# A change to a kernel

A Trainium2 kernel in Tile. Each change is traced through the code before it is run; then its result is given, and at the end why.

## The inputs

From the reference program:

~~~python
D_MODEL = 1024
BATCH = 1
SEQ = 256
DEPTH = 2
GRID_W = 64
CTX_LEN = 256
HEAD_DIM = 64
N_SLOTS = D_MODEL // HEAD_DIM
CONV_CH = D_MODEL // 2
CONV_W = 3
NA_HEADS = N_SLOTS // 2
NA_ROWS = 8
NA_COLS = 16
SWA_HEADS = N_SLOTS // 2
SWA_KV_HEADS = max(1, SWA_HEADS // 4)
SWA_WINDOW = 128
BLOCK = 128
DIFF_HEADS = N_SLOTS // 4
D_FF = 256 * math.ceil(8 * D_MODEL / 3 / 256)
N_EXPERTS = 8
TOP_K = 2
D_FF_EXPERT = D_FF // 2
ROPE_THETA = 10000.0
EPS = 1e-6
NEG = -1e30
N_EVEN = (DEPTH + 1) // 2
N_ODD = DEPTH // 2
NA_W = NA_HEADS * HEAD_DIM
EV_Q = 3 * CONV_CH + NA_W
EV_KV = 2 * NA_W
EV_OUT = CONV_CH + NA_W
C_Q = SWA_HEADS * HEAD_DIM
C_KV = SWA_KV_HEADS * HEAD_DIM
D_QK = DIFF_HEADS * 2 * HEAD_DIM
D_V = DIFF_HEADS * 2 * HEAD_DIM
OD_Q = C_Q + D_QK
OD_KV = 2 * C_KV + D_QK + D_V
OD_OUT = C_Q + D_V
NORM_EPS = 1e-6
D_FF_2 = 2816
CONV_CH_2 = 1024
CONV_WIDTH = 31
SSM_D_INNER = 1024
SSM_HEAD_DIM = 64
SSM_HEADS = SSM_D_INNER // SSM_HEAD_DIM
SSM_GROUPS = 2
def setup_inputs(seed=0):
    out = dict(first_inputs(seed))
    for name, value in second_inputs(seed + 1).items():
        if name != "x":
            out[name + "_2"] = value
    return out
def setup_inputs(seed=0):
    import zlib
    import numpy as np
    out = dict(_drawn_inputs(seed))
    spreads = {}
    factors = {'ev_q_g': 8.0,
     'ev_k_g': 8.0,
     'ev_rpb': 8.0,
     'od_cq_g': 8.0,
     'od_ck_g': 8.0,
     'od_sink': 8.0,
     'od_dq_g': 6.592,
     'od_dk_g': 3.808,
     'od_lam_q1': 2.892,
     'od_lam_k2': 4.086,
     'od_subln_g': 3.364,
     'conv_dw_b_2': 2.708,
     'conv_ln_b_2': 5.211,
     'ssm_conv_b_2': 3.173}
    for name, (base, spread) in spreads.items():
        noise = np.random.default_rng([zlib.crc32(name.encode()), seed]).standard_normal(out[name].shape)
        drawn = base * np.exp(spread * noise) if base else spread * noise
        out[name] = jnp.asarray(drawn.astype(out[name].dtype))
    for name, factor in factors.items():
        out[name] = (out[name] * factor).astype(out[name].dtype)
    return out
~~~

## The kernel

This version passes the check below. Parts that the changes do not touch are left out, as marked.

~~~python
import math
from collections import deque
from contextlib import ExitStack, nullcontext
import numpy as np
import concourse.bass as bass
import concourse.tile as tile
from concourse import mybir
from concourse._compat import with_exitstack
F32 = mybir.dt.float32
F32R = mybir.dt.float32r
I32 = mybir.dt.int32
AF = mybir.ActivationFunctionType
OP = mybir.AluOpType
AX = mybir.AxisListType
D = 1024
# ... lines 16 to 18 left out
C_ID, C_TRI, C_AFTER, C_BEFORE, C_IOTA, C_COL, C_TIE = 0, 128, 256, 384, 512, 640, 704
C_N = 768
# ... lines 21 to 27 left out
def shape_constants():
    p = np.arange(128)
    cm = np.zeros((128, C_N), np.float32)
# ... lines 31 to 37 left out
    c0 = np.clip(cq - 8, 0, 48)[:, None]
# ... lines 39 to 43 left out
    pos = np.stack([t // 64, t % 64], -1).astype(np.float32)
# ... lines 45 to 64 left out
class Side:
    def __init__(self, rate):
        self.rate, self.credit, self.tasks, self.posts = rate, 0.0, deque(), deque()
    def post(self, n, f):
        self.posts.append([n, f])
    def step(self):
# ... lines 71 to 81 left out
    def tick(self):
        self.credit += self.rate
        while self.credit >= 1.0:
            self.credit -= 1.0
            if not self.step():
                self.credit = 0.0
    def until(self, done):
        while not done() and self.step():
            pass
    def drain(self):
        while self.step():
            pass
class Prep:
    def __init__(self, net, src, scale, bias=None, name="x", late=False):
        self.net, self.src, self.scale, self.bias, self.name, self.late = net, src, scale, bias, name, late
        self.xs, self.done, self.o, self.rs = {}, set(), None, {}
# ... lines 98 to 100 left out
    def a(self, tt):
        if tt in self.xs or self.late:
            return
        n = self.net
        rs = self.norm(tt)
        x = n.t4([128, 1024], "xs")
        n.nc.vector.tensor_scalar(x, self.src(tt), rs, None, op0=OP.mult)
        self.xs[tt] = x
    def b(self, tt):
        if tt in self.done:
            return
        self.a(tt)
        self.done.add(tt)
        n = self.net
        if self.o is None:
            self.o = n.opnd(self.name)
        ts = slice(tt * 128, (tt + 1) * 128)
        x = self.src(tt) if self.late else self.xs.pop(tt)
# ... lines 119 to 121 left out
    def at(self, k, tt):
        ts = slice(tt * 128, (tt + 1) * 128)
        return self.o[0][:, k, ts], self.o[1][:, k, ts]
class Net:
    def __init__(self, ctx, tc, ins, out, stop=None):
        self.tc, self.nc, self.I, self.out, self.stop = tc, tc.nc, ins, out, stop
        E = ctx.enter_context
        self.cp = E(tc.tile_pool(name="cst", bufs=1))
        self.wr_p = E(tc.tile_pool(name="wr", bufs=3))
        self.wh_p = E(tc.tile_pool(name="wh", bufs=3))
        self.wl_p = E(tc.tile_pool(name="wl", bufs=3))
        self.a8_p = E(tc.tile_pool(name="a8", bufs=12))
        self.t4_p = E(tc.tile_pool(name="t4", bufs=4))
        self.t2_p = E(tc.tile_pool(name="t2", bufs=8))
        self.s_p = E(tc.tile_pool(name="small", bufs=20))
        self.ps_p = E(tc.tile_pool(name="ps", bufs=8, space=bass.MemoryType.PSUM))
# ... lines 138 to 143 stand in the diff
        for e in self.later:
            e[0] -= 1
        while self.later and self.later[0][0] <= 0:
            self.later.popleft()[1]()
        for s in self.sides:
            s.tick()
    def flush(self):
        while self.later:
            self.later.popleft()[1]()
    def a8(self, shape, dt, name):
        return self.a8_p.tile(shape, dt, name=name, tag="a8")
    def t4(self, shape, name, dt=F32):
        return self.t4_p.tile(shape, dt, name=name, tag="t4")
    def t2(self, shape, name, dt=F32):
        return self.t2_p.tile(shape, dt, name=name, tag="t2")
    def sm(self, n, name, dt=F32):
        tag, bufs = ("s8", 20) if n <= 8 else ("s32", 8)
        return self.s_p.tile([128, n], dt, name=name, tag=tag, bufs=bufs)
    def ps(self, shape, name):
        return self.ps_p.tile(shape, F32, name=name, tag="ps")
    def mm(self, out, lhsT, rhs, start=True, stop=True):
        self.nc.tensor.matmul(out, lhsT, rhs, start=start, stop=stop)
    def tr(self, out, in_):
        self.nc.tensor.transpose(out, in_, self.ident)
    def mm3(self, out, a, b, start, stop):
        self.mm(out, a[0], b[0], start, False)
        self.mm(out, a[0], b[1], False, False)
        self.mm(out, a[1], b[0], False, stop)
    def mm3s(self, out, a, b):
        ps = ((a[0], b[0]), (a[0], b[1]), (a[1], b[0]))
        return [lambda i=i, x=x, y=y: self.mm(out, x, y, i == 0, i == 2) for i, (x, y) in enumerate(ps)]
    def copy(self, out, in_, scale=1.0):
        self.nc.scalar.activation(out, in_, AF.Copy, scale=scale)
    def split(self, h, l, src):
        self.nc.scalar.activation(h, src, AF.Copy)
        self.split_op = self.nc.vector.tensor_sub(l, src, h.bitcast(F32))
    def split_scaled(self, h, l, src, scale):
        self.nc.scalar.activation(h, src, AF.Copy, scale=scale)
        self.split_op = self.nc.vector.scalar_tensor_tensor(l, src, scale, h.bitcast(F32), op0=OP.mult, op1=OP.subtract)
    def pin(self, **n):
        for kind, k in n.items():
            got = self.pinned[kind][:k]
            while len(got) < k:
# ... lines 187 to 192 stand in the diff
            return self.pinned[kind][i - 3][:, 0:shape[1] * shape[2]].rearrange("p (k c) -> p k c", k=shape[1])
        pool = {"r": self.wr_p, "h": self.wh_p, "l": self.wl_p}[kind]
        return pool.tile(shape, dt, name="w" + kind, tag="w")
    def unit(self, parts, kt, big=False):
        cols = sum(n for _, n in parts)
        raw = self.a8([128, kt, cols], F32, "wbr") if big else self.wtile("r", [128, kt, cols], F32)
        o = 0
        for ap, n in parts:
# ... lines 201 to 210 stand in the diff
                self.split(h[:, ks], l[:, ks], raw[:, ks])
        return h, l
    def wunit(self, parts, kt):
        return self.halves(self.unit(parts, kt))
    def wunits(self, parts, nk=8, step=4):
        return [self.wunit(parts(k * 128, min(k + step, nk) * 128), min(step, nk - k)) for k in range(0, nk, step)]
    def rsqrt(self, ss, n, scale, ss0=None):
        v = self.nc.vector
        x = self.sm(n, "rx")
        if ss0 is None:
            v.tensor_scalar(x, ss, scale, EPS, op0=OP.mult, op1=OP.add)
        else:
            x0 = self.sm(1, "rx0")
            v.tensor_scalar(x0, ss0, scale, EPS, op0=OP.mult, op1=OP.add)
            v.tensor_scalar(x, ss, scale, x0, op0=OP.mult, op1=OP.add)
        i = self.sm(n, "ri", I32)
        v.tensor_scalar(i, x.bitcast(I32), 1, None, op0=OP.logical_shift_right)
        y = self.sm(n, "ry")
# ... lines 229 to 231 left out
        else:
            x2 = self.sm(1, "rx2")
            v.tensor_scalar(x2, x, -0.5, None, op0=OP.mult)
            x = x2
        t = self.sm(n, "rt")
        for _ in range(3):
# ... lines 238 to 244 left out
    def sumsq(self, src, ss=None):
        ss = self.sm(1, "ssq") if ss is None else ss
        scr = self.t2([128, 512], "scr")
        self.nc.scalar.activation(scr[:, :src.free_size()], src, AF.Square, accum_out=ss)
        return ss
    def rms(self, halves, scale=1.0 / D):
        a, b = [self.sumsq(x) for x in halves]
        return self.rsqrt(b, 1, scale, a)
    def consts(self):
        nc, I = self.nc, self.I
        self.cm = self.cp.tile([128, C_N], F32, name="cm")
        nc.sync.dma_start(self.cm[:, 0:128], I["k_cm"][:, 0:128])
        self.ident = self.cm[:, C_ID:C_ID + 128]
# ... lines 258 to 272 left out
        nc, I = self.nc, self.I
        o = 0
        for name, sel, n in rows:
# ... lines 276 to 298 left out
    def v(self, name, sel, k, n=1):
# ... lines 300 to 305 left out
        for k0 in range(0, nk, per):
            kn = min(per, nk - k0)
            p = self.ps([128, kn, nt], "tp")
# ... lines 309 to 329 left out
    def block(self, out, lhs, tt, us, cs=slice(None), ks=None, first=True, last=True):
        step = us[0][0].shape[1]
# ... lines 332 to 337 left out
    def swiglu(self, lhs, nff, w1, w2, ntt, done, enter=None, lead=1, tail=2, pre=None, rs=None):
# ... lines 339 to 341 left out
        acc, hid, hh, w2u, pairs = {}, {}, {}, {}, {}
        def units(i):
            c0, n = chunks[i]
            return self.wunits(lambda r0, r1: w1(r0, r1, c0, n))
        def first(i, tt, us):
            n = chunks[i][1]
            p = self.ps([128, 2 * n], "gu")
            self.block(p, lhs, tt, us)
            g = self.t2([128, n], "sg")
            if rs is None:
                nc.scalar.activation(g, p[:, 0:n], AF.Silu)
                nc.vector.tensor_mul(g, g, p[:, n:2 * n])
            else:
                nc.scalar.activation(g, p[:, 0:n], AF.Silu, scale=rs[tt])
                nc.vector.scalar_tensor_tensor(g, p[:, n:2 * n], rs[tt], g, op0=OP.mult, op1=OP.mult)
            hid[i, tt] = g
        def turn(i):
            kt = chunks[i][1] // 128
            tp = self.ps([128, kt, ntt * 128], "ht")
            for tt in range(ntt):
                g = hid.pop((i, tt))
                for k in range(kt):
                    self.tr(tp[:, k, tt * 128:(tt + 1) * 128], g[:, k * 128:(k + 1) * 128])
            if ntt == 2:
                if i // 2 not in pairs:
                    pairs[i // 2] = self.a8([128, 2, 2, 2, 256], F32R, "hid")
                h, l = (pairs[i // 2][:, i % 2, j, 0:kt] for j in range(2))
            else:
                h, l = (self.t2([128, kt, 128], "hh", F32R) for j in range(2))
            self.split(h, l, tp)
            hh[i] = (h, l)
        def second(i, tt):
            c0, n = chunks[i]
            kt = n // 128
            if i not in w2u:
                w2u[i] = self.wunit([(w2[c0:c0 + n, :], 1024)], kt)
            h, l = hh[i]
            ts = slice(tt * 128, (tt + 1) * 128)
            for half in range(2):
                if i == 0:
                    acc[tt, half] = self.ps([128, 512], "acc")
                cs = slice(half * 512, half * 512 + 512)
                for k in range(kt):
                    self.mm3(acc[tt, half], (h[:, k, ts], l[:, k, ts]), (w2u[i][0][:, k, cs], w2u[i][1][:, k, cs]),
                             c0 + k == 0, c0 // 128 + k == nkt - 1)
                if c0 + n == nff:
                    done(tt, half, acc[tt, half])
            self.tick()
# ... lines 390 to 393 left out
        for tt in range(ntt):
# ... lines 395 to 413 left out
        for tt in range(1, ntt):
            for i in range(max(0, n_ - tail), n_):
                second(i, tt)
    def silu_c(self):
        nc, I = self.nc, self.I
# ... lines 419 to 423 left out
        self.sc = self.cp.tile([128, 8, 2], F32, name="sc")
# ... lines 425 to 428 left out
    def ada_raw(self, c, big=True):
        raw = []
# ... lines 431 to 436 left out
    def ada_rows(self, raw, between=lambda: None, hold=None):
# ... lines 438 to 533 left out
        ss = self.sm(nh * len(ps), "hss")
# ... lines 535 to 538 left out
        rs = self.rsqrt(ss, nh * len(ps), 1.0 / 64)
# ... lines 540 to 544 left out
    def layer0(self):
        nc, I = self.nc, self.I
        V = nc.vector
# ... lines 548 to 550 left out
        raw = {0: self.ada_raw(0, False)}
        xs = []
        for tt in range(4):
# ... lines 554 to 560 left out
        raw[2] = self.ada_raw(2)
        ur = [self.unit(parts(0)(0, 512), 4)]
        rows = [self.rows_in(VEC_ROWS[0], vr[:, 0])]
        raw[1] = self.ada_raw(1)
        raw[3] = self.ada_raw(3)
# ... lines 566 to 568 left out
        xT = [self.a8([128, 4, 512], F32, "xT%d" % i) for i in range(2)]
# ... lines 570 to 600 left out
        r0 = self.ada_rows(raw[0])
        for tt in range(2):
# ... lines 603 to 617 left out
        acc = self.a8([128, 2, 512], F32, "adacc")
# ... lines 619 to 621 left out
        def first(tt):
            p0[tt] = self.ps([128, 384], "pj")
            self.block(p0[tt], lhs, tt, us, last=False)
        first(0)
        first(1)
        for tt in range(4):
# ... lines 628 to 651 left out
                u.S = net.ps([128, 512], "S")
# ... lines 653 to 671 left out
                u.S = net.ps([128, 2, 256], "S")
# ... lines 673 to 719 left out
                def turn():
                    tp = net.ps([128, 4, 128], "ynt")
                    for qt in range(4):
                        net.tr(tp[:, qt], y[:, 2 * qt:2 * qt + 2, :])
                    net.split(yT[1][0][:, f], yT[1][1][:, f], tp.rearrange("p a b -> p (a b)"))
# ... lines 725 to 743 left out
                def turn(g=g, t0=t0, ns=ns):
                    tp = self.ps([128, 2, 256], "qkt")
                    for i, n in enumerate(ns):
                        for j in range(2):
                            self.tr(tp[:, j, i * 128:(i + 1) * 128], n[:, 2 * j:2 * j + 2, :])
                    ts = slice(t0 * 128, t0 * 128 + 256)
                    self.split_scaled(g.q[0][:, ts], g.q[1][:, ts], tp[:, 0], qg)
                    self.split_scaled(g.k[0][:, ts], g.k[1][:, ts], tp[:, 1], kg)
                    if t0:
                        att.tasks.append(g.run())
                        if g.f == 0:
                            ada.tasks.append(self.ada_cols(0, 2, 3, (0, 1), "g1", True))
                            ada.tasks.append(self.ada_cols(0, 3, 5, (0, 1)))
# ... lines 757 to 783 left out
        att.drain()
# ... lines 785 to 792 left out
        nc.vector.tensor_scalar(self.ones_r, self.ident, 0.0, 1.0, op0=OP.mult, op1=OP.add)
# ... lines 794 to 800 left out
        for half in range(2):
# ... lines 802 to 817 left out
        ada.drain()
# ... lines 819 to 827 left out
        nc, I = self.nc, self.I
        V = nc.vector
        w1, w3, w2 = I["ffn_w1"][0], I["ffn_w3"][0], I["ffn_w2"][0]
        acc = [self.a8([128, 2, 1024], F32, "facc%d" % s) for s in range(2)]
# ... lines 832 to 837 left out
        hid, g2 = {}, []
# ... lines 839 to 885 left out
                    p = self.ps([128, 512], "o0")
# ... lines 887 to 921 left out
        nc, I = self.nc, self.I
        V = nc.vector
# ... lines 924 to 932 left out
        sink, lam, two, sg = keep[:, 0:8], keep[:, 8:9], keep[:, 9:11], keep[:, 11:12]
# ... lines 934 to 940 left out
        V.tensor_scalar(lam, lam, LAM_INIT, None, op0=OP.add)
# ... lines 942 to 955 left out
    def layer1(self, nxt):
        nc, I = self.nc, self.I
        V = nc.vector
        net = self
        self.sides = []
        od, rt, sink, lam, sg = self.tab1
# ... lines 962 to 964 left out
        def rope(n, i, ni, tt, perm=False):
# ... lines 966 to 982 left out
        big = self.a8([128, 2048], F32, "swa")
# ... lines 984 to 990 left out
        for t0 in (0, 2):
# ... lines 992 to 1003 left out
            def turn(ns=ns, t0=t0):
                tp = self.ps([128, 2, 128], "ckt")
                for i in range(2):
                    self.tr(tp[:, i], ns[i])
                self.copy(ck[:, t0 * 128:t0 * 128 + 256], tp.rearrange("p a b -> p (a b)"),
                          self.v("od_ck_g", "h", 0) if t0 else 1.0)
            self.defer(4, turn)
        us = self.wunits(lambda r0, r1: [(w[r0:r1, 0:512], 512)])
        for tt in range(2):
# ... lines 1013 to 1016 left out
            def turn(n=n, tt=tt):
                tp = self.ps([128, 4, 128], "cqt")
                for f in range(4):
                    self.tr(tp[:, f], n[:, 2 * f:2 * f + 2, :])
                self.copy(cq[:, :, tt * 128:(tt + 1) * 128], tp)
                att.tasks.append(swa_run(tt))
# ... lines 1023 to 1029 left out
                u.S = net.ps([128, 512], "S")
# ... lines 1031 to 1049 left out
        def swa_run(qt):
# ... lines 1051 to 1061 left out
            def turn():
                tp = self.ps([128, 4, 128], "yct")
                for f in range(4):
                    self.tr(tp[:, f], y[:, 2 * f:2 * f + 2])
                self.split(yT[0][:, 0:4, qs], yT[1][:, 0:4, qs], tp)
                self.ready.add(("swa", qt))
# ... lines 1068 to 1077 left out
                    s = net.ps([128, 512], "S")
# ... lines 1079 to 1094 left out
        class Group:
# ... lines 1096 to 1104 left out
            def run(g):
# ... lines 1106 to 1109 left out
                ss = net.sm(2, "yss")
# ... lines 1111 to 1114 left out
                def turn():
                    tp = net.ps([128, 256], "ydt")
                    for qt in range(2):
                        net.tr(tp[:, qt * 128:(qt + 1) * 128], y[:, qt])
                    net.split_scaled(yT[0][:, 4 + h], yT[1][:, 4 + h], tp, sg)
                    net.ready.add(("diff", h))
                att.post(3, turn)
                yield
        for h in range(4):
            g = Group(h)
            us = self.wunits(lambda r0, r1: [(w[r0:r1, c + h * 128:c + h * 128 + 128], 128) for c in (512, 1280, 1792)])
            for t0 in (2, 0):
# ... lines 1127 to 1139 left out
                def turn(g=g, t0=t0, ns=ns, nh=nh):
                    tp = self.ps([128, nh // 2, 256], "dqt")
                    for i, n in enumerate(ns):
                        for j in range(nh // 2):
                            self.tr(tp[:, j, i * 128:(i + 1) * 128], n[:, 2 * j:2 * j + 2, :])
                    if t0:
                        self.copy(g.k[:, 256:512], tp[:, 0], self.v("od_dk_g", "h", 0))
                    else:
                        self.copy(g.q, tp[:, 0])
                        self.copy(g.k[:, 0:256], tp[:, 1])
                        att.tasks.append(g.run())
# ... lines 1151 to 1153 left out
        mo = self.moe_start()
        att.rate = 1.5
        ada.drain()
        def gates():
# ... lines 1158 to 1160 left out
        us, ps = {}, {}
# ... lines 1162 to 1167 left out
        for r in range(2):
            for half in range(2):
                raw = self.unit([(wo[r * 512:r * 512 + 512, half * 512:half * 512 + 512], 512)], 4)
# ... lines 1171 to 1180 left out
        att.drain()
        self.flush()
        self.sides = []
        for tt in range(2):
            for half in range(2):
                cs = slice(half * 512, half * 512 + 512)
                self.block(ps[tt, half], lambda k, t: tuple(o[:, k, t * 128:(t + 1) * 128] for o in yT), tt, us[half],
                           ks=[(1, 3)], first=False)
                y = self.t2([128, 512], "yg")
                V.tensor_mul(y, ps[tt, half], mo["g1"][:, cs])
                last = V.tensor_add(self.h[:, tt, cs], self.h[:, tt, cs], y)
        if self.stop != "h1m":
            with self.tc.issue_after(last.ins):
                mo["norm"](0)
            mo["norm"](1)
            mo["choose"]()
        if self.stop == "h1m":
            return
        self.moe(mo, nxt if self.stop != "h1f" else None)
    def moe_start(self):
        nc = self.nc
        V = nc.vector
        mo = {}
        rw = self.cp.tile([128, 8, 8], F32, name="rw")
        nc.scalar.dma_start(rw, self.I["moe_router"][0].rearrange("(k p) e -> p k e", p=128))
        sc, sh = self.ms(1, 0, 1)
        def shift():
            t = self.t4([128, 8, 128], "shb")
            for k in range(8):
                self.copy(t[:, k], self.ones, sh(k))
            p = self.ps([128, 8], "rb")
            for k in range(8):
                self.mm(p, t[:, k], rw[:, k], k == 0, k == 7)
            mo["rb"] = self.cp.tile([128, 8], F32, name="rb")
            self.nc.vector.tensor_copy(mo["rb"], p)
        def norm(tt):
            if "xh" not in mo:
                mo["xh"] = self.a8([128, 2, 1024], F32R, "mxh")
# ... lines 1219 to 1255 stand in the diff
                                    lg[:, i, :, None].to_broadcast([128, 8, 8]), op=op)
            V.tensor_mul(eq.rearrange("p i a b -> p i (a b)"), eq.rearrange("p i a b -> p i (a b)"),
# ... lines 1258 to 1267 stand in the diff
        nc, I, tc = self.nc, self.I, self.tc
        V = nc.vector
        g2 = mo["g2"]
        sc, sh = self.ms(1, 0, 1)
        xh, xl = mo["xh"], mo["xl"]
        gates, mask, pos, lg, rank = (mo[n] for n in ("gates", "mask", "pos", "lg", "rank"))
        def weigh():
            s0 = self.sm(16, "s0").rearrange("p (i e) -> p i e", i=2)
            s1 = self.sm(16, "s1").rearrange("p (i e) -> p i e", i=2)
            V.tensor_scalar(s0, rank, 0.0, None, op0=OP.is_equal)
            V.tensor_scalar(s1, rank, 1.0, None, op0=OP.is_equal)
            vv = self.sm(8, "topv")
            scr = self.sm(8, "tscr")
            for i in range(2):
                V.tensor_tensor_reduce(scr, s0[:, i], lg[:, i], 1.0, 0.0, OP.mult, OP.add, vv[:, i:i + 1])
                V.tensor_tensor_reduce(scr, s1[:, i], lg[:, i], 1.0, 0.0, OP.mult, OP.add, vv[:, 2 + i:3 + i])
            V.tensor_sub(vv[:, 4:6], vv[:, 2:4], vv[:, 0:2])
            nc.scalar.activation(vv[:, 4:6], vv[:, 4:6], AF.Exp)
            V.tensor_scalar(vv[:, 6:8], vv[:, 4:6], 1.0, None, op0=OP.add)
            V.reciprocal(vv[:, 0:2], vv[:, 6:8])
            V.tensor_mul(vv[:, 2:4], vv[:, 4:6], vv[:, 0:2])
            for i in range(2):
                V.tensor_scalar(s0[:, i], s0[:, i], vv[:, i:i + 1], None, op0=OP.mult)
                V.scalar_tensor_tensor(gates[:, i], s1[:, i], vv[:, 2 + i:3 + i], s0[:, i], op0=OP.mult, op1=OP.add)
        before = self.cm[:, C_BEFORE:C_BEFORE + 128]
        p = self.ps([128, 3, 8], "pos")
        self.mm(p[:, 0], before, mask[:, 0])
        self.mm(p[:, 1], before, mask[:, 1], True, False)
# ... lines 1296 to 1344 stand in the diff
            P[pair] = (gT, ST, gs)
            for k in range(8):
                p = self.ps([128, 256], "mgp")
                n = 0
                for x in (xh, xl):
                    for i in range(2):
                        self.mm(p, x[:, i, k * 128:(k + 1) * 128], S[:, i], n == 0, n == 3)
                        n += 1
                a = self.t2([128, 256], "am")
                nc.scalar.activation(a, p, AF.Identity, scale=sc(k), bias=sh(k))
                self.split(gT[0][:, k], gT[1][:, k], a)
                yield
            for j in range(2):
                e = 2 * pair + j
                p = self.ps([128, 256], "stp")
                for i in range(2):
                    self.tr(p[:, i * 128:(i + 1) * 128], S[:, i, j * 128:(j + 1) * 128].bitcast(F32))
                self.copy(ST[:, j], p)
                pg = self.ps([128, 1], "gsp")
                for i in range(2):
# ... lines 1365 to 1370 stand in the diff
                n = 0
                for j in range(2):
                    for x in (oh, ol):
                        self.mm(p, ST[:, j, i * 128:(i + 1) * 128], x[:, j, half * 512:half * 512 + 512], n == 0, n == 3)
                        n += 1
                return p
            def put(i, half, p):
                cs = slice(half * 512, half * 512 + 512)
                y = self.t2([128, 512], "ymo")
                V.tensor_mul(y, p, g2[:, cs])
                V.tensor_add(self.h[:, i, cs], self.h[:, i, cs], y)
            if nxt is not None and pair == 3:
                ps = [product(i, half) for i in range(2) for half in range(2)]
                for half in range(2):
                    put(0, half, ps[half])
                nxt.b(0)
                with self.tc.issue_after(self.split_op.ins):
                    for half in range(2):
                        put(1, half, ps[2 + half])
                return
            for i in range(2):
# ... lines 1392 to 1425 stand in the diff
        V = self.nc.vector
        rs = self.rsqrt(ss[1], 1, 1.0 / D, ss[0])
        if half_scale != 1.0:
            V.tensor_scalar(rs, rs, half_scale, None, op0=OP.mult)
        for half in range(2):
            cs = slice(half * 512, half * 512 + 512)
            y = self.t2([128, 512], "py")
            V.scalar_tensor_tensor(y, ps[half], rs, g[:, cs], op0=OP.mult, op1=OP.mult)
            V.tensor_add(self.h[:, i, cs], self.h[:, i, cs], y)
            if out is not None:
                (self.nc.scalar if half else self.nc.sync).dma_start(out[i * 128:(i + 1) * 128, cs], self.h[:, i, cs])
    def gain_row(self, l, n):
        g = self.t4([128, 1024], "grow")
# ... lines 1439 to 1442 left out
    def finish(self, l, gn, scale, nxt):
        g = self.gain_row(l, gn)
        got, ss = {}, {}
        def done(tt, half, p):
            got[tt, half] = p
            ss[tt, half] = self.sumsq(p)
            if half:
                self.post_norm([got[tt, 0], got[tt, 1]], [ss[tt, 0], ss[tt, 1]], tt, g, scale,
                               self.out[0] if nxt is None else None)
                if nxt is not None:
                    nxt.a(tt)
        return done
    def half_ffn(self, l, j, x, nxt):
        w1, w2 = self.I["ffn_w1_2"][l, j], self.I["ffn_w2_2"][l, j]
        self.swiglu(x.at, 2816, lambda r0, r1, c0, n: [(w1[r0:r1, c0:c0 + n], n), (w1[r0:r1, 2816 + c0:2816 + c0 + n], n)],
                    w2, 2, self.finish(l, (1, 5)[j], 0.5, nxt), x.b, 2, 4, rs=x.rs)
    def ssm(self, x, nxt):
        nc, I = self.nc, self.I
        V = nc.vector
# ... lines 1462 to 1493 left out
        def taps_pe(f):
# ... lines 1495 to 1502 left out
            nxt = diags(0)
            yield
            for j0 in range(0, 31, 4):
                dh = nxt
                if j0 + 4 < 31:
                    nxt = diags(j0 + 4)
# ... lines 1509 to 1540 left out
        self.pin(h=1,l=1)
        us = [glu_units(0), glu_units(1)]
        gl = [[], []]
        for tt in range(2):
# ... lines 1545 to 1547 left out
        self.pin(h=0, l=0)
# ... lines 1549 to 1560 left out
        for tt in range(2):
# ... lines 1562 to 1564 left out
        for tt in range(2):
            V.scalar_tensor_tensor(dt3[:, tt], p[:, tt], x.rs[tt], pr[:, 0:16], op0=OP.mult, op1=OP.add)
        mxz = self.sm(32, "mxz")
        V.tensor_scalar(mxz, dt, 0.0, None, op0=OP.max)
# ... lines 1569 to 1572 left out
        V.tensor_scalar(s, ab, 2.0, None, op0=OP.add)
# ... lines 1574 to 1589 left out
        after = self.cm[:, C_AFTER:C_AFTER + 128]
# ... lines 1591 to 1596 left out
        xT = self.a8([128, 8, 256], F32, "xsT")
# ... lines 1598 to 1618 left out
        def state():
# ... lines 1620 to 1642 left out
            for g in range(2):
                sp = self.ps([128, 512], "stp")
# ... lines 1645 to 1664 left out
        class Quad:
# ... lines 1666 to 1686 left out
            def pv(u):
                c, g, hq = u.c, u.g, u.hq
                cs = slice(c * 128, c * 128 + 128)
# ... lines 1690 to 1734 left out
        ssd.drain()
        pconv.drain()
        for tt in range(2):
# ... lines 1738 to 1777 left out
        for half in range(2):
# ... lines 1779 to 1782 left out
        conv.drain()
        self.sides = []
        done = self.finish(0, 3, 1.0, nxt)
        self.pin(h=1,l=1)
        us = [self.wunits(lambda r0, r1: [(wo[r0:r1, half * 512:half * 512 + 512], 512)]) for half in range(2)]
        for tt in range(2):
            for half in range(2):
                self.block(po[tt, half], lambda k, t: tuple(o[:, k, t * 128:(t + 1) * 128] for o in ya), tt, us[half],
                           first=False)
                done(tt, half, po[tt, half])
    def dilated(self, x, nxt):
        nc, I = self.nc, self.I
        V = nc.vector
# ... lines 1796 to 1800 left out
        class Unit:
# ... lines 1802 to 1809 left out
                    s = net.ps([128, len(gs) * n], "S")
# ... lines 1811 to 1829 left out
            def pv(u):
                g, h, qt = u.g, u.h, u.qt
                nt = 3 * (qt + 1)
                for j in range(nt):
                    b, kt = j // (qt + 1), j % (qt + 1)
# ... lines 1835 to 1886 left out
        att.drain()
        self.sides = []
        done = self.finish(1, 3, 1.0, nxt)
        wo = I["attn_w_o_2"][0]
        us = [self.wunit([(wo[:, half * 512:half * 512 + 512], 512)], 4) for half in range(2)]
        for tt in range(2):
# ... lines 1893 to 1898 left out
    def run(self):
# ... lines 1900 to 1913 left out
        for name, f, nx in steps:
            n = None if nx is None or stop == name else self.prep_h(*nx)
            self.pin(r=1,h=2,l=2)
# ... lines 1917 to 1920 left out
_INS = ['x', 'c', 'ctx', 'c_ctx', 'ada_w', 'ada_b', 'norm1_g', 'norm2_g', 'ev_w_in', 'ev_conv_w', 'ev_q_g', 'ev_k_g',
        'ev_rpb', 'ev_w_out', 'ffn_w1', 'ffn_w3', 'ffn_w2', 'od_w_in', 'od_cq_g', 'od_ck_g', 'od_sink', 'od_dq_g',
        'od_dk_g', 'od_lam_q1', 'od_lam_k1', 'od_lam_q2', 'od_lam_k2', 'od_subln_g', 'od_w_out', 'moe_router',
        'moe_w1', 'moe_w3', 'moe_w2', 'norm_g_2', 'ffn_w1_2', 'ffn_w2_2', 'hyb_w_in_2', 'conv_dw_w_2', 'conv_dw_b_2',
        'conv_ln_g_2', 'conv_ln_b_2', 'ssm_conv_w_2', 'ssm_conv_b_2', 'ssm_dt_bias_2', 'ssm_a_log_2', 'ssm_d_2',
        'ssm_norm_g_2', 'hyb_w_out_2', 'attn_w_qkv_2', 'attn_w_o_2']
def build(inputs, stop=None):
    import concourse.bacc as bacc
    nc = bacc.Bacc("TRN2", target_bir_lowering=False, num_devices=1)
    arrays, args = {}, {}
# ... lines 1931 to 1938 stand in the diff
    out = nc.dram_tensor("out_0_dram", (1, 256, 1024), F32, kind="ExternalOutput").ap()
    with tile.TileContext(nc) as tc:
        with ExitStack() as ctx:
            Net(ctx, tc, args, out, stop).run()
    return nc, arrays
def kernel(**inputs):
    from concourse.bass_utils import run_bass_kernel_spmd
    nc, arrays = build(inputs)
    r = run_bass_kernel_spmd(nc, [arrays], core_ids=[0])
    return r.results[0]["out_0_dram"]
~~~

## The check

Each version is built for the chip and then run in the instruction-level simulator with its race detector on. The run must end, and the outputs must be finite and agree with the reference within bounds. A version can fail by a data race, a semaphore race, a deadlock, NaN or inf, wrong values, a read of memory that it has not written, or a refusal by the build. The simulator fills memory that was never written with NaN and refuses most reads of bytes that still belong to an earlier tile. Tile gives a tile its slot at its first write; tiles of one tag take their slots in the order in which the code first writes them, while other ready work may be reordered; a deadlock over slots is found when the kernel is built.

## Change 1, to the kernel above

~~~diff
--- before.py
+++ after.py
@@ -138,6 +138,7 @@
         self.sides, self.later, self.ready = [], deque(), set()
         self.guard = None
         self.pinned, self.count = {"r": [], "h": [], "l": []}, {"r": 0, "h": 0, "l": 0}
+        self.only = {}
     def defer(self, n, f):
         self.later.append([n, f])
     def tick(self):
@@ -187,6 +188,9 @@
                 got.append(self.a8([128, 2048], F32 if kind == "r" else F32R, "wx" + kind))
             self.pinned[kind] = got
     def wtile(self, kind, shape, dt):
+        if self.only.get(kind):
+            self.only[kind].append(self.only[kind].pop(0))
+            return self.only[kind][-1][:, 0:shape[1] * shape[2]].rearrange("p (k c) -> p k c", k=shape[1])
         i = self.count[kind] % (3 + len(self.pinned[kind]))
         self.count[kind] += 1
         if i >= 3:
@@ -201,10 +205,10 @@
             self.nc.sync.dma_start(raw[:, :, o:o + n], ap.rearrange("(k p) c -> p k c", p=128))
             o += n
         return raw
-    def halves(self, raw):
+    def halves(self, raw, width=1024):
         kt, cols = raw.shape[1:]
         h, l = [self.wtile(x, [128, kt, cols], F32R) for x in "hl"]
-        step = max(1, 1024 // cols)
+        step = max(1, width // cols)
         for k in range(0, kt, step):
             ks = slice(k, min(k + step, kt))
             with self.tc.issue_after(self.guard.ins) if self.guard else nullcontext():
@@ -1219,37 +1223,41 @@
                 mo["xl"] = self.a8([128, 2, 1024], F32R, "mxl")
                 mo["xT"] = self.a8([128, 8, 256], F32, "mxT")
                 mo["ss"] = self.sm(4, "mss").rearrange("p (a b) -> p a b", a=2)
+                mo["p"] = {}
                 route = self.cp.tile([128, 5, 2, 8], F32, name="route")
                 for i, name in enumerate(("gates", "mask", "pos", "lg", "rank")):
                     mo[name] = route[:, i]
             h, xT = self.h[:, tt], mo["xT"]
+            ps = []
             for k0 in range(0, 8, 4):
                 p = self.ps([128, 4, 128], "mtp")
                 for k in range(4):
                     self.tr(p[:, k], h[:, (k0 + k) * 128:(k0 + k + 1) * 128])
+                ps.append(p)
+            for half in range(2):
+                self.sumsq(h[:, half * 512:half * 512 + 512], mo["ss"][:, half, tt:tt + 1])
+            for k0, p in ((0, ps[0]), (4, ps[1])):
                 for k in range(4):
                     dst = xT[:, k0 + k, tt * 128:(tt + 1) * 128]
                     if k % 2:
                         V.tensor_scalar(dst, p[:, k], sc(k0 + k), None, op0=OP.mult)
                     else:
                         self.copy(dst, p[:, k], sc(k0 + k))
-            for half in range(2):
-                self.sumsq(h[:, half * 512:half * 512 + 512], mo["ss"][:, half, tt:tt + 1])
+                if tt and not k0:
+                    ss = mo["ss"]
+                    V.tensor_add(ss[:, 0], ss[:, 0], ss[:, 1])
+                    mo["rs"] = self.rsqrt(ss[:, 0], 2, 1.0 / D)
+        def logits(tt):
+            p = mo["p"][tt] = self.ps([128, 8], "rl")
+            for k in range(8):
+                self.mm(p, mo["xT"][:, k, tt * 128:(tt + 1) * 128], rw[:, k], k == 0, k == 7)
         def choose():
-            p = self.ps([8, 256], "rl")
-            for k in range(8):
-                self.mm(p, rw[:, k], mo["xT"][:, k], k == 0, k == 7)
-            ss = mo["ss"]
-            V.tensor_add(ss[:, 0], ss[:, 0], ss[:, 1])
-            rs = mo["rs"] = self.rsqrt(ss[:, 0], 2, 1.0 / D)
-            lr = self.t2([8, 256], "lr")
-            V.tensor_copy(lr, p)
-            p = self.ps([128, 2, 8], "rlt")
             for i in range(2):
-                nc.tensor.transpose(p[:, i], lr[:, i * 128:(i + 1) * 128], self.ident[0:8, 0:8])
+                logits(i)
+            p, rs = mo["p"], mo["rs"]
             lg, gt, eq = mo["lg"], self.t2([128, 2, 8, 8], "gt"), self.t2([128, 2, 8, 8], "eq")
             for i in range(2):
-                V.scalar_tensor_tensor(lg[:, i], p[:, i], rs[:, i:i + 1], mo["rb"], op0=OP.mult, op1=OP.add)
+                V.scalar_tensor_tensor(lg[:, i], p[i], rs[:, i:i + 1], mo["rb"], op0=OP.mult, op1=OP.add)
             for t, op in ((gt, OP.is_gt), (eq, OP.is_equal)):
                 for i in range(2):
                     V.tensor_tensor(t[:, i], lg[:, i, None, :].to_broadcast([128, 8, 8]),
@@ -1258,10 +1266,7 @@
                          self.cm[:, None, C_TIE:C_TIE + 64].to_broadcast([128, 2, 64]))
             V.tensor_add(gt, gt, eq)
             V.tensor_reduce(mo["rank"], gt, AX.X, OP.add)
-            op = V.tensor_scalar(mo["mask"], mo["rank"], 1.5, None, op0=OP.is_lt)
-            with self.tc.issue_after(op.ins):
-                for i in range(2):
-                    self.split_scaled(mo["xh"][:, i], mo["xl"][:, i], self.h[:, i], rs[:, i:i + 1])
+            mo["chosen"] = V.tensor_scalar(mo["mask"], mo["rank"], 1.5, None, op0=OP.is_lt)
         mo.update(norm=norm, choose=choose, rw=rw, shift=shift)
         return mo
     def moe(self, mo, nxt):
@@ -1296,49 +1301,74 @@
         self.mm(p[:, 1], self.ones, mask[:, 0], False, True)
         self.mm(p[:, 2], self.ones, mask[:, 0], True, False)
         self.mm(p[:, 2], self.ones, mask[:, 1], False, True)
+        def halve(i, after):
+            with tc.issue_after(after.ins):
+                self.split_scaled(xh[:, i], xl[:, i], self.h[:, i], mo["rs"][:, i:i + 1])
+        halve(0, mo["chosen"])
         V.tensor_copy(pos, p[:, 0:2])
         cnt = self.sm(1, "cnt")
         V.tensor_reduce(cnt, p[:, 2], AX.X, OP.max)
         cnti = self.cp.tile([128, 1], I32, name="cnti")
-        last = V.tensor_copy(cnti, cnt)
-        raws = [self.unit(self.moe_w1(0, u * 512, u * 512 + 512, 0, 256), 4, big=True) for u in range(2)]
+        V.tensor_copy(cnti, cnt)
         rv = nc.values_load(cnti[0:1, 0:1], min_val=0, max_val=256)
-        with tc.If(rv > 128):
+        seq = self.moe_seq()
+        raws = [self.moe_raw(key, True) for key in seq[:2]] + [self.moe_raw(key) for key in seq[2:5]]
+        S0, op = self.moe_pick(0, 0, pos, mask, self.t4([128, 2, 256], "S0", F32R))
+        halve(1, op)
+        with tc.issue_after(self.split_op.ins):
+            ready = [self.halves(raw, 2048) for raw in raws[:3]]
+        with tc.If(rv > 128, preferred_fallthrough_block=False):
             weigh()
-            self.moe_pass(1, xh, xl, gates, mask, pos, sc, sh, g2)
-        self.pin(r=1,h=0,l=0)
-        def pre():
-            weigh()
-            return [self.halves(raw) for raw in raws]
-        self.moe_pass(0, xh, xl, gates, mask, pos, sc, sh, g2, pre, nxt)
+            self.only = {kind: [self.a8([128, 2048], F32 if kind == "r" else F32R, "ov" + kind)] for kind in "rhl"}
+            self.moe_pass(1, xh, xl, gates, mask, pos, sc, sh, g2, [], 1)
+            self.only = {}
+        tc.no_sync_barrier()
+        self.pin(r=1, h=1, l=1)
+        self.moe_pass(0, xh, xl, gates, mask, pos, sc, sh, g2, ready, 1, raws[3:], S0, weigh, nxt)
         self.pin(r=0, h=0, l=0)
-    def moe_w1(self, e, r0, r1, c0, n):
-        return [(self.I[w][0][e][r0:r1, c0:c0 + n], n) for w in ("moe_w1", "moe_w3")]
-    def moe_pass(self, sp, xh, xl, gates, mask, pos, sc, sh, g2, pre=None, nxt=None):
-        nc, I = self.nc, self.I
+    def moe_seq(self):
+        items = [(e, i) for e in range(8) for i in range(6)]
+        seq = []
+        for n in range(len(items) + 2):
+            if n < len(items):
+                seq += [items[n] + (u,) for u in range(2 if items[n][1] < 5 else 1)]
+            if n >= 2:
+                seq.append(items[n - 2] + (2,))
+        return seq
+    def moe_raw(self, key, big=False):
+        e, i, u = key
+        shape = [128, 2 if i < 5 else 1, 1024] if u == 2 else [128, 4, 512] if i < 5 else [128, 8, 256]
+        raw = self.a8(shape, F32, "wbr") if big else self.wtile("r", shape, F32)
+        src = self.I["k_w2"][e, i] if u == 2 else self.I["k_w13"][e, 2 * i + u]
+        self.nc.sync.dma_start(raw, src[:, 0:shape[1] * shape[2]].rearrange("p (k c) -> p k c", k=shape[1]))
+        return raw
+    def moe_pick(self, sp, pair, pos, mask, S=None):
+        V = self.nc.vector
+        S = self.t2([128, 2, 256], "S1h", F32R) if S is None else S
+        for i in range(2):
+            for j in range(2):
+                e = 2 * pair + j
+                pp = pos[:, i, e:e + 1]
+                if sp:
+                    pp2 = self.sm(1, "pp2")
+                    V.tensor_scalar(pp2, pp, -128.0, None, op0=OP.add)
+                    pp = pp2
+                op = V.tensor_scalar(S[:, i, j * 128:(j + 1) * 128], self.cm[:, C_IOTA:C_IOTA + 128], pp,
+                                     mask[:, i, e:e + 1], op0=OP.is_equal, op1=OP.mult)
+        return S, op
+    def moe_pass(self, sp, xh, xl, gates, mask, pos, sc, sh, g2, ready, more, raws=(), S0=None, weigh=None, nxt=None):
+        nc = self.nc
         V = nc.vector
-        w2 = I["moe_w2"][0]
-        iota = self.cm[:, C_IOTA:C_IOTA + 128]
         side = Side(1.0)
         self.sides = [side]
-        P = {}
+        P, gathered = {}, set()
         if sp:
             gT0 = self.opnd("mg")
             o0 = [self.a8([128, 2, 1024], F32R, "mo%d" % i) for i in range(2)]
-        q = {}
-        def gather(pair):
-            S = self.t2([128, 2, 256], "S1h", F32R)
-            for i in range(2):
-                for j in range(2):
-                    e = 2 * pair + j
-                    pp = pos[:, i, e:e + 1]
-                    if sp:
-                        pp2 = self.sm(1, "pp2")
-                        V.tensor_scalar(pp2, pp, -128.0, None, op0=OP.add)
-                        pp = pp2
-                    q["sel"] = V.tensor_scalar(S[:, i, j * 128:(j + 1) * 128], iota, pp, mask[:, i, e:e + 1],
-                                               op0=OP.is_equal, op1=OP.mult)
-            yield
+        def gather(pair, S=None):
+            if S is None:
+                S = self.moe_pick(sp, pair, pos, mask)[0]
+                yield
             gT = gT0 if sp else self.opnd("mg")
             ST = self.t2([128, 2, 256], "ST", F32R)
             gs = self.sm(2, "gslot")
@@ -1365,6 +1395,7 @@
                     self.mm(pg, S[:, i, j * 128:(j + 1) * 128].bitcast(F32), gates[:, i, e:e + 1], i == 0, i == 1)
                 V.tensor_copy(gs[:, j:j + 1], pg)
                 yield
+            gathered.add(pair)
         def scatter(pair, ST, oh, ol):
             def product(i, half):
                 p = self.ps([128, 512], "msc")
@@ -1392,34 +1423,86 @@
                 for half in range(2):
                     put(i, half, product(i, half))
                     yield
-        g = gather(0)
+        seq, raws = deque(self.moe_seq()), deque(raws)
+        for _ in ready:
+            seq.popleft()
+        ready, acc, hid, hh, o = deque(ready), {}, {}, {}, {}
+        def split_next():
+            if seq:
+                key = seq.popleft()
+                ready.append(self.halves(raws.popleft() if raws else self.moe_raw(key), 2048))
+        def first(e, i):
+            pair, j = divmod(e, 2)
+            gT = P[pair][0]
+            n = 256 if i < 5 else 128
+            p = self.ps([128, 2 * n], "gu")
+            k = 0
+            while k < 8:
+                h, l = ready.popleft()
+                for q in range(h.shape[1]):
+                    self.mm3(p, [x[:, k, j * 128:(j + 1) * 128] for x in gT], (h[:, q], l[:, q]), k == 0, k == 7)
+                    k += 1
+                if k == 8:
+                    g = self.t2([128, n], "sg")
+                    nc.scalar.activation(g, p[:, 0:n], AF.Silu)
+                    V.tensor_mul(g, g, p[:, n:2 * n])
+                    hid[e, i] = g
+                split_next()
+                self.tick()
+        def turn(e, i):
+            g = hid.pop((e, i))
+            kt = 2 if i < 5 else 1
+            tp = self.ps([128, kt, 128], "ht")
+            for k in range(kt):
+                self.tr(tp[:, k], g[:, k * 128:(k + 1) * 128])
+            x = self.t2([128, 2, kt, 128], "hh", F32R)
+            self.split(x[:, 0], x[:, 1], tp)
+            hh[e, i] = x
+        def second(e, i):
+            pair, j = divmod(e, 2)
+            x = hh.pop((e, i))
+            h, l = ready.popleft()
+            for half in range(2):
+                if i == 0:
+                    acc[half] = self.ps([128, 512], "acc")
+                cs = slice(half * 512, half * 512 + 512)
+                for k in range(h.shape[1]):
+                    self.mm3(acc[half], (x[:, 0, k], x[:, 1, k]), (h[:, k, cs], l[:, k, cs]), i == 0 and k == 0, i == 5)
+                if i == 5:
+                    if j == 0 and half == 0:
+                        o[pair] = o0 if sp else [self.a8([128, 2, 1024], F32R, "mo%d" % q) for q in range(2)]
+                    gs = P[pair][2]
+                    self.split_scaled(o[pair][0][:, j, cs], o[pair][1][:, j, cs], acc.pop(half), gs[:, j:j + 1])
+            split_next()
+            self.tick()
+            if i == 5 and j == 1:
+                side.tasks.append(scatter(pair, P.pop(pair)[1], *o.pop(pair)))
+        g = gather(0, S0)
+        if S0 is None:
+            next(g)
         next(g)
-        if pre:
-            with self.tc.issue_after(q["sel"].ins):
-                pre = pre()
-        for _ in range(8):
+        if weigh:
+            weigh()
+        for _ in range(7):
             next(g)
         side.tasks.append(g)
-        for pair in range(4):
-            gT, ST, gs = P.pop(pair)
-            o = o0 if sp else []
-            for j in range(2):
-                e = 2 * pair + j
-                if j == 1 and pair < 3 and not sp:
-                    side.tasks.append(gather(pair + 1))
-                def done(tt, half, p):
-                    cs = slice(half * 512, half * 512 + 512)
-                    if not o:
-                        o.extend(self.a8([128, 2, 1024], F32R, "mo%d" % i) for i in range(2))
-                    self.split_scaled(o[0][:, j, cs], o[1][:, j, cs], p, gs[:, j:j + 1])
-                self.swiglu(lambda k, tt: tuple(o[:, k, j * 128:(j + 1) * 128] for o in gT), 1408,
-                            lambda r0, r1, c0, n: self.moe_w1(e, r0, r1, c0, n), w2[e], 1, done, pre=pre)
-                pre = None
-            side.drain()
-            side.tasks.append(scatter(pair, ST, *o))
-            if sp and pair < 3:
-                side.tasks.append(gather(pair + 1))
-                side.drain()
+        for _ in range(more):
+            split_next()
+        items = [(e, i) for e in range(8) for i in range(6)]
+        for n in range(len(items) + 2):
+            if n < len(items):
+                e, i = items[n]
+                if i == 0 and e % 2 == 0 and e:
+                    if sp:
+                        side.tasks.append(gather(e // 2))
+                    side.until(lambda: e // 2 in gathered)
+                if i == 0 and e % 2 and e < 7 and not sp:
+                    side.tasks.append(gather(e // 2 + 1))
+                first(e, i)
+            if 0 < n <= len(items):
+                turn(*items[n - 1])
+            if n >= 2:
+                second(*items[n - 2])
         side.drain()
         self.sides = []
     def post_norm(self, ps, ss, i, g, half_scale, out=None):
@@ -1931,8 +2014,17 @@
     consts = dict(zip(("k_cm", "k_od", "k_dl"), shape_constants()))
     col = np.arange(64)
     rel = np.clip(col[None, :] - col[:, None] + 15, 0, 30)
+    w13 = np.stack([np.asarray(inputs[w])[0] for w in ("moe_w1", "moe_w3")], 2).reshape(8, 8, 128, 2, 1408)
+    k13 = np.zeros((8, 11, 128, 2048), np.float32)
+    w13, k13[:, 10] = w13.transpose(0, 2, 1, 3, 4), w13[..., 1280:].transpose(0, 2, 1, 3, 4).reshape(8, 128, 2048)
+    for i in range(10):
+        k13[:, i] = w13[:, :, i % 2 * 4:i % 2 * 4 + 4, :, i // 2 * 256:i // 2 * 256 + 256].reshape(8, 128, 2048)
+    consts["k_w13"] = k13
+    k2 = np.zeros((8, 12, 128, 1024), np.float32)
+    k2[:, 0:11] = np.asarray(inputs["moe_w2"])[0].reshape(8, 11, 128, 1024)
+    consts["k_w2"] = k2.reshape(8, 6, 2, 128, 1024).transpose(0, 1, 3, 2, 4).reshape(8, 6, 128, 2048)
     consts["k_rpb"] = np.asarray(inputs["ev_rpb"])[0][:, 4:11][:, :, rel].transpose(0, 2, 1, 3)
-    for name in [n for n in _INS if n != "ev_rpb"] + list(consts):
+    for name in [n for n in _INS if n not in ("ev_rpb", "moe_w1", "moe_w2", "moe_w3")] + list(consts):
         a = np.ascontiguousarray(inputs[name] if name in inputs else consts[name])
         arrays[f"in_{name}_dram"] = a
         args[name] = nc.dram_tensor(f"in_{name}_dram", a.shape, mybir.dt.from_np(a.dtype), kind="ExternalInput").ap()
~~~

### Trace

1. Hunks in order.
- `self.only` is added; `wtile` rotates over `self.only[kind]` when it is set; `halves` gains `width`.
- `norm`: both `mtp` tiles are transposed first, `sumsq` moves ahead of the copies, `rsqrt` moves into `norm(1)`.
- `logits`/`choose`: one `[128, 8]` PSUM tile per token tile; the split into `xh`, `xl` leaves `choose`.
- `moe`: `halve`, five raw loads, `S0` in tag `t4`, three `halves` before the `If`, three `ov` tiles of tag `a8` inside it, `no_sync_barrier`, `pin(r=1, h=1, l=1)`.
- `moe_seq`, `moe_raw`, `moe_pick`: new; `gather` takes `S`, fills `gathered`.
- `moe_pass`: one pipelined loop of `first`, `turn`, `second` replaces `swiglu`.
- `build`: `k_w13`, `k_w2` replace the three expert weights.

2. Host layout. The stack has shape `[8, 1024, 2, 1408]`, reshaped to `[e, k, p, 2, c]`. The right side of the tuple assignment uses the old `w13`, so `k13[:, 10]` is `[e, p, 8, 2, 128]` = 2048 columns. Rows `i < 10` hold 4 k-tiles × 2 × 256 = 2048. `moe_raw` reads `k_w13[e, 2 * i + u]`: `i = 4, u = 1` gives 9, `i = 5, u = 0` gives 10. Each k-slice holds w1 then w3, matching `p[:, 0:n]` and `p[:, n:2 * n]`. `k_w2[e, 5]` holds block 10 in columns 0:1024, which is what shape `[128, 1, 1024]` reads. The layout agrees.

3. `norm`. Does `rsqrt` see all four sums? It is traced at `tt = 1, k0 = 0`, after both `sumsq` calls of `tt = 1` and all of `norm(0)`. `ss[:, 0] += ss[:, 1]` runs once. ScalarE and VectorE copy from one `mtp` tile as before; the Trainium skill, "PSUM — Partial Sum Buffer", states that two engines reading one bank and quadrant collide, and Tile serialises such a pair within a tensor.

4. `logits`. `lhsT` is `[128, 128]`, `rw[:, k]` is `[128, 8]`, both F32; the output has tokens on partitions, the layout the old transpose gave. Each tile has its own bank, started by `k == 0`.

5. `halve`. `xh[:, 0]`, `xl[:, 0]` are written by `halve(0, ...)`, index 1 by `halve(1, op)`, both before the `If`; the first readers are the `mgp` matmuls. `mo["rs"]` is read only before the `If`.

6. Unit order. `seq` runs (0,0,0), (0,0,1), (0,1,0), (0,1,1), (0,2,0), (0,2,1), (0,0,2), and so on. The loop consumes `first(items[n])` then `second(items[n - 2])`, the same order. `first` with `i < 5` pops two units of 4 k-tiles, with `i = 5` one unit of 8. In pass 0 `seq` drops 3 keys and `raws[3:]` are keys 3 and 4. In `second`, `i == 5` has one k, so `stop` falls on the last `mm3`. `acc` for expert e+1 opens at n = 6e+8, after `acc.pop` at n = 6e+7.

7. Pass 1 with one fixed tile per kind. `ready = []`, `more = 1`: one unit is split, popped, its matmuls traced, then `split_next()` overwrites the same tile. Each write is traced after the reads of the former content, so Tile orders it. `scatter(0)` is queued at n = 13 and `o0` is next written at n = 19, well over four ticks later. `gather(1)` is queued at n = 12, after `first(1, 5)` at n = 11 last read `gT0`.

8. Pass 0 depth of the `h` ring. `pin(r=1,h=2,l=2)` in `run` belongs to the later steps as printed; nothing printed pins before `layer1`. Units U0 to U2 then take the three pool slots, allocated outside the `If` and read after it; pass 1 never asks the `wh`, `wl`, `wr` pools, by the early return in `wtile`. After `pin(h=1)` the index is `count % 4`. The extra `split_next()` allocates U3 while U0 to U2 are unread. If `count % 4` is not 3 there, U3 is a pool tile waiting for U0's slot.

9. Does that wait close a cycle? U3's split runs on ScalarE and VectorE. U0's readers need `gT`, whose splits are all traced before it (`next(g)` eight times). They do not need U3. In general unit n+4 is traced right after the matmuls of unit n. Worst phase, pinned index landing on U6: U3, U4, U5 wait for U0, U1, U2. U4 is traced after U0's matmuls but needs U1's; those need only `gT` and the PSUM tile `gu`. U5 is traced after the `Silu` of item (0,0) and needs U2's matmuls, which need a free bank. No cycle appears. In steady state three of any four consecutive units are pool tiles, so each waits on a unit already consumed in program order. The pinned tile is rewritten by unit n+4 after unit n's reads are traced.

10. Raw ring. Keys 2, 3, 4 hold the three `wr` slots; key 2 is split before the `If`, keys 3 and 4 at the first two `split_next()` calls. Later raws are split at once.

11. Tag `a8`, 12 slots, inside the `If`. Live, `self.h` apart: `xh`, `xl`, `gT0` (taken as 2; `opnd` is left out), `o0` 2, `ov` 3: nine. The two `wbr` tiles are released after their splits before the `If`, where formerly they stayed live across it. The count rises from 8 to 9. `mxT` ends at `logits`. Where `self.h` and `g2` live is left out.

12. Tag `a8` in pass 0. Live at the peak, `self.h` apart: pinned 3, `xh`, `xl`, two `gT` pairs, one `o` pair: eleven, against nine before. `o[pair]` opens at n = 12·pair+7, when only the current `gT` is live; the next `gather` starts at n = 12·pair+6. `scatter(pair)` is queued at n = 12·pair+13, by which time the old `gT` ended at n = 12·pair+11. In `scatter(3)`, `nxt.b(0)` takes an operand after `gT` and `xh`, `xl` have ended. One slot of margin remains for unseen tiles; earlier `yT` tiles have ended.

13. PSUM, 8 banks. Steady: two `acc`, `gu`, `ht`, one side tile. At `scatter(3)`, run after n = 49's `second` popped both `acc`, four `msc` tiles plus `nxt.b(0)` fit.

14. `gates` and `P`. `weigh()` is traced after the first k step and before any `gsp` matmul, which starts at the ninth `next`. `P[0]` is set by the first `next(g)`. `gs` of pair 0 is filled by the side task within two ticks, before `second(0, 5)`. `gathered` is filled one step after the last yield, and `side.until` drives that step; `Side.step` is left out. `e` in the `gsp` matmul is set in its own loop.

15. `S0` in `t4` is `[128, 2, 256]`, 2 KiB, written before the `If` by the same F32R `tensor_scalar` form as before, and live until `gather(0)` ends. It takes one of four slots; pass 1 uses none as printed. Tag `t2` holds `S`, two `ST`, `am`, two `sg`, two `hh` (now one tile each) and `ymo` only briefly; `gather` and `scatter` run in turn on one side queue, so the peak stays near eight with short waits. A `halves` step of `2048 // cols` covers a whole unit in one instruction.

16. New builder calls `preferred_fallthrough_block=False` and `tc.no_sync_barrier()`: the Trainium skill does not say anything of the first, and no printed line makes them illegal.

17. Forecast. No printed line gives a wrong value or an unwritten read. The remaining risk is a slot deadlock in `a8`, `t2` or the four-deep `h` ring. The riskiest new access is U3's split while three units are unread; it is closed by U0's readers, which do not need U3. The version is expected to pass.

Verdict before the run: it passes the check (chance of passing: 66 in 100).

### Result

The version passed the check. It also gave the right result on a Trainium2 chip.

## Why change 1 passed

A near version deadlocked:

~~~text
DeadlockException: Deadlock detected!
Tile wr_11845 (needed by I-11846, InstDMACopy from kernel.py::1340) is waiting for a slot of tag 'w' of pool 'wr' (bufs=3); all of that tag's slots are held by wr_8234, wr_8236, wr_8238.
Tile S1h_8273 (needed by I-8247, BassTileConditionalBlock from kernel.py::1318) is waiting for a slot of tag 't2' of pool 't2' (bufs=8); only 1 of that tag's slots is held (by S1h_8240), but this control-flow block can't start until as many are free as its body uses.
If the tiles on a line above must be live at the same time, raise bufs= for their tag or give some of them another tag.
  line 2037, in kernel: nc, arrays = build(inputs)
[cut]
~~~

From that version to this one (the hunks that bear on the fault; 3 others are left out):

~~~diff
--- before.py
+++ after.py
@@ -1314,13 +1314,16 @@
         seq = self.moe_seq()
         raws = [self.moe_raw(key, True) for key in seq[:2]] + [self.moe_raw(key) for key in seq[2:5]]
-        first = self.moe_pick(0, 0, pos, mask)
-        halve(1, first[1])
+        S0, op = self.moe_pick(0, 0, pos, mask, self.t4([128, 2, 256], "S0", F32R))
+        halve(1, op)
+        with tc.issue_after(self.split_op.ins):
+            ready = [self.halves(raw, 2048) for raw in raws[:3]]
         with tc.If(rv > 128, preferred_fallthrough_block=False):
             weigh()
-            self.only = {"r": [self.a8([128, 2048], F32, "ovr%d" % i) for i in range(2)]}
-            self.moe_pass(1, xh, xl, gates, mask, pos, sc, sh, g2, 3)
+            self.only = {kind: [self.a8([128, 2048], F32 if kind == "r" else F32R, "ov" + kind)] for kind in "rhl"}
+            self.moe_pass(1, xh, xl, gates, mask, pos, sc, sh, g2, [], 1)
             self.only = {}
+        tc.no_sync_barrier()
         self.pin(r=1, h=1, l=1)
-        self.moe_pass(0, xh, xl, gates, mask, pos, sc, sh, g2, 4, raws, first[0], weigh, nxt)
+        self.moe_pass(0, xh, xl, gates, mask, pos, sc, sh, g2, ready, 1, raws[3:], S0, weigh, nxt)
         self.pin(r=0, h=0, l=0)
     def moe_seq(self):
@@ -1340,7 +1343,7 @@
         self.nc.sync.dma_start(raw, src[:, 0:shape[1] * shape[2]].rearrange("p (k c) -> p k c", k=shape[1]))
         return raw
-    def moe_pick(self, sp, pair, pos, mask):
+    def moe_pick(self, sp, pair, pos, mask, S=None):
         V = self.nc.vector
-        S = self.t2([128, 2, 256], "S1h", F32R)
+        S = self.t2([128, 2, 256], "S1h", F32R) if S is None else S
         for i in range(2):
             for j in range(2):
~~~

The weakest place is the `tc.If(rv > 128, ...)` block in `moe`. The deciding rule comes from the message, which says of this control-flow block, waiting on tag `t2`, that it "can't start until as many are free as its body uses". A tile written before the `If` whose readers can run only after it must therefore stay out of any tag that the body needs in full.

In the near version `first = self.moe_pick(0, 0, pos, mask)` drew its tile from `t2`, and pass 0 reads that tile after the block. The message names this: `S1h_8273`, needed by the conditional block I-8247, waits on tag `t2` (bufs=8) while `S1h_8240` holds one slot. One held slot blocking the start means the body takes all 8.

The line that keeps this version right is `self.moe_pick(0, 0, pos, mask, self.t4([128, 2, 256], "S0", F32R))` with the new `S` argument: `S0` crosses the block in `t4`, and `t2` is left to the body.

The message's other line, `wr_11845` waiting on `wr_8234`, `wr_8236`, `wr_8238`, likely follows from the first: those are the three raws of `seq[2:5]`, split only in pass 0, behind the stuck block. Whether moving `S0` alone suffices was not run.

The trace in hindsight. The trace reached the pass by a partly wrong cause: step 17 names U3's split as riskiest, while the near version's message points at `t2` at the `If`. Steps 8 and 15 hold the deciding facts, tiles crossing the block outside the tags that the body needs in full, but step 15 never says why `S0` left `t2`. Step 12 is false in "when only the current `gT` is live": `gather(1)` is queued at n = 6 and writes its `gT` within a few ticks, while `first` reads the old pair until n = 11, so both pairs are live when `o[0]` opens at n = 7. That moment is the peak of eleven which the step counts; the count itself depends on `opnd`, left out. Steps 8, 11, 12, 14 rested on left-out lines, step 16 on absence. The pass settles the slot doubts.

To carry over. When a change hoists work ahead of a `tc.If` and reads its tiles after the block, list each such tile's tag and check that the slots left free cover what the body uses of that tag.
